# A change to a kernel

A Trainium2 kernel in raw Bass. Each change is traced through the code before it is run; then its result is given, and at the end why.

## The inputs

From the reference program:

~~~python
D_MODEL = 1024
BATCH = 1
SEQ = 256
DEPTH = 2
N_A_LAYERS = DEPTH // 2
N_B_LAYERS = DEPTH - N_A_LAYERS
D_FF = 2816
CHUNK = 128
GMLP_HALF = 2 * D_MODEL
GMLP_GROUPS = 16
GMLP_GROUP_DIM = GMLP_HALF // GMLP_GROUPS
N_HEADS = 8
QK_NOPE = 128
QK_ROPE = 64
V_DIM = 128
KV_RANK = 256
Q_RANK = 512
Q_BLOCK = 128
ROPE_THETA = 10000.0
RMS_EPS = 1e-6
LN_EPS = 1e-5
NEG_INF = -1e30
DEPTH_2 = 1
HEAD_DIM = 64
N_HEADS_FOX = 8
N_HEADS_DSA = 8
N_IDX_HEADS = 8
IDX_DIM = 64
TOPK_MAX = 256
N_BUCKETS = 32
MAX_DISTANCE = 128
EPS = 1e-6
NEG_INF_2 = -1e30
FOX_W = N_HEADS_FOX * HEAD_DIM
DSA_W = N_HEADS_DSA * HEAD_DIM
IDX_Q_W = N_IDX_HEADS * IDX_DIM
IN_SPLITS = (FOX_W, FOX_W, FOX_W, N_HEADS_FOX,
             DSA_W, HEAD_DIM, HEAD_DIM,
             IDX_Q_W, IDX_DIM, N_IDX_HEADS,
             D_MODEL, D_MODEL)
IN_WIDTH = 3 * FOX_W + N_HEADS_FOX + DSA_W + 2 * HEAD_DIM + IDX_Q_W + IDX_DIM + N_IDX_HEADS + 2 * D_MODEL
_drawn_inputs = setup_inputs
def setup_inputs(seed=0):
    out = dict(first_inputs(seed))
    for name, value in second_inputs(seed + 1).items():
        if name != "x":
            out[name + "_2"] = value
    return out
def setup_inputs(seed=0):
    import zlib
    import numpy as np
    out = dict(_drawn_inputs(seed))
    spreads = {}
    factors = {'ffn_post_g': 3.542,
     'mix_pre_g': 2.792,
     'gmlp_ln_g': 6.138,
     'gmlp_ln_b': 6.276,
     'gmlp_b_s': 4.107,
     'kv_norm_g': 4.412,
     'kv_a_norm_g': 4.65,
     'mla_q_norm_g': 8.0,
     'ffn1_norm_2': 8.0,
     'mix_norm_2': 6.732,
     'b_forget_2': 8.0,
     'fox_q_norm_2': 8.0,
     'fox_k_norm_2': 8.0,
     'dsa_q_norm_2': 8.0,
     'dsa_k_norm_2': 8.0,
     'ffn2_norm_2': 22.195,
     'rel_bias_2': 5.154}
    for name, (base, spread) in spreads.items():
        noise = np.random.default_rng([zlib.crc32(name.encode()), seed]).standard_normal(out[name].shape)
        drawn = base * np.exp(spread * noise) if base else spread * noise
        out[name] = __import__('jax').numpy.asarray(drawn.astype(out[name].dtype))
    for name, factor in factors.items():
        out[name] = (out[name] * factor).astype(out[name].dtype)
    return out
~~~

## The kernel

This version passes the check below. Parts that the changes do not touch are left out, as marked.

~~~python
import math
from contextlib import ExitStack
import numpy as np
import concourse.bass as bass
import concourse.mybir as mybir
F32 = mybir.dt.float32
F32R = mybir.dt.float32r
I32 = mybir.dt.int32
ALU = mybir.AluOpType
ACT = mybir.ActivationFunctionType
AX = mybir.AxisListType
P = 128
NB = 2
TOK = NB * P
D = 1024
KT = D // P
BANK = 512
UNIT = 1024
RAW = 5
SPLIT = 10
# ... lines 21 to 27 left out
class Signal:
    def __init__(self, nc, ctx, name, by=1):
        self.sem = ctx.enter_context(nc.semaphore(name))
        self.by, self.n, self.at, self.known = by, 0, {}, False
    def mark(self, *events):
        self.n += self.by
        for event in events:
            self.at[event] = self.n
        return self.by
    def after(self, event):
        return self.at[event] if self.known else self.at.get(event, 1)
# ... lines 39 to 42 left out
class Banks:
    def __init__(self, nc, ctx, name, n):
        self.sems = [ctx.enter_context(nc.semaphore(f"{name}{i}_emptied")) for i in range(n)]
        self.n, self.at = [0] * n, {}
    def take(self, event, place=None):
        place = sum(self.n) % len(self.n) if place is None else place
        self.at[event] = place, self.n[place]
# ... lines 50 to 52 left out
    def sem(self, event):
        return self.sems[self.place(event)]
    def former(self, event):
        return self.at.get(event, (0, 0))[1]
    def emptied(self, event):
        return self.former(event) + 1
# ... lines 59 to 61 left out
    def then_inc(self, sem, by):
        return self
    def wait_ge(self, sem, value):
        return self
# ... lines 66 to 70 left out
EMPTIES = ("silu", "h_add", "plain_add", "gelu2", "kv_out", "ql_out", "iq_small", "head_norm", "fv", "gate")
TAKES = {"mix": "mix_u", "kT": "kT", "v": "v", "qr": "qr", "qn": "qn", "att0": "att0", "att3": "att3", "index": "index",
         "cum": "cum"}
class Step:
# ... lines 75 to 82 stand in the diff
        for j, kts in units:
            self.units.append(j)
            self.pieces.append([(kt, i, c, n, bank, source or self.source, arrival or self.arrival)
                                for i, kt in enumerate(kts) for c, n, bank in cols])
        return self
    def last_unit(self, bank):
        return [j for j, ps in zip(self.units, self.pieces) if any(p[4] == bank for p in ps)][-1]
# ... lines 90 to 96 stand in the diff
        kts = w.shape[0] // P
        per = max(1, min(UNIT // width, kts))
        wv = w.rearrange("(c p) n -> p c n", p=P)
        out = []
        for k0 in range(0, kts, per):
            k1 = min(kts, k0 + per)
            self.units.append([(wv[:, k0:k1, a:b], b - a) for a, b in ranges])
            out.append((len(self.units) - 1, list(range(k0, k1))))
        return out
    def shape(self, j):
        return self.units[j][0][0].shape[1], sum(w for _, w in self.units[j])
    def step(self, work=None):
        self.steps.append(Step(work))
        return self.steps[-1]
    def pair_free(self):
        return any(c is None or c in self.emitted for c in self.holders)
# ... lines 113 to 118 left out
    def emit(self, cue):
        if cue[0] in TAKES:
            assert self.pair_free(), cue
            self.take_pair(cue, (TAKES[cue[0]], *cue[1:]))
        self.steps[-1].cues.append(cue)
        self.emitted.add(cue)
    def seen(self, *cue):
        return lambda: cue in self.emitted
    def chain(self, b, *items):
        def run():
            for item in items:
                if isinstance(item, int):
                    for _ in range(item):
                        yield
                elif callable(item):
                    while not item():
                        yield
                else:
                    while item[0] in TAKES and not self.pair_free():
                        yield
                    self.emit(item)
        self.active.append((b, run()))
    def turn(self, b=None):
        for item in list(self.active):
            if (b is None or item[0] == b) and item in self.active:
                for _ in item[1]:
                    break
                else:
                    self.active.remove(item)
    def finish(self, b=None):
        tries = 0
        while any(b is None or item[0] == b for item in self.active):
            self.step()
            self.turn(b if tries % 16 < 15 else None)
            tries += 1
            assert tries < 2000, [c for c in self.active]
    def pump(self, limit=SPLIT):
        for _ in range(limit):
            if self.n_split < len(self.units) and (self.n_split < SPLIT or self.n_used > self.n_split - SPLIT):
                self.steps[-1].after.append(self.n_split)
                self.n_split += 1
    def need(self, j):
        while self.n_split <= j:
            assert self.n_split < SPLIT or self.n_used > self.n_split - SPLIT
# ... lines 163 to 181 stand in the diff
                    self.step()
                    self.turn()
                self.take_pair((*g.name, b), g.emptied_by(b))
            for kt, _, _, _, _, _, arrival in g.pieces[i]:
# ... lines 186 to 215 left out
def gain_plan(d):
    at, plan = 0, []
# ... lines 218 to 229 left out
def build(nc, d, out):
    ctx = ExitStack()
    with ctx:
        def sb(name, shape, dt=F32, scope=None):
            return (scope or ctx).enter_context(nc.sbuf_tensor(name, shape, dt))
        ps = ctx.enter_context(nc.psum_tensor("ps", [P, 8 * BANK], F32))
# ... lines 236 to 239 left out
        work = sb("work", [P, NB, D])
        nT = (sb("nT_hi", [P, KT, TOK], F32R), sb("nT_lo", [P, KT, TOK], F32R))
# ... lines 242 to 244 left out
        stat = sb("stat", [P, NB, 64])
# ... lines 246 to 260 left out
        turned = sb("turn", [P, NB, 2, 32], F32, setup)
# ... lines 262 to 282 left out
        cT = (sb("cT_hi", [P, 2, TOK], F32R, latents), sb("cT_lo", [P, 2, TOK], F32R, latents))
        krT = sb("krT", [P, TOK], F32, latents)
        kv_nat = sb("kv_nat", [P, NB, BANK], F32, latents)
        ffn_memory(2)
        with ExitStack() as scope:
# ... lines 288 to 297 stand in the diff
        outer = ExitStack()
        oa = (sb("x_oa_hi", [P, 4, TOK], F32R, outer), sb("x_oa_lo", [P, 4, TOK], F32R, outer))
        ob = (sb("x_ob_hi", [P, 4, TOK], F32R, outer), sb("x_ob_lo", [P, 4, TOK], F32R, outer))
        with ExitStack() as scope:
            qz = sb("x_qz", [P, 8, TOK], F32, scope)
            dqz = sb("x_dqz", [P, 8, TOK], F32, scope)
# ... lines 304 to 306 left out
            fv = sb("x_fv", [P, NB, BANK], F32, scope)
            dv = sb("x_dv", [P, NB, 64], F32, scope)
            bias2 = sb("x_bias", [P, D], F32, scope)
            x_p = sb("x_p", [P, 2, D], F32, scope)
# ... lines 311 to 328 left out
        def bank(i, a=0, n=BANK):
            return ps[:, i * BANK + a:i * BANK + a + n]
        def cols(b):
            return slice(b * P, (b + 1) * P)
# ... lines 333 to 340 left out
        pairs = Banks(nc, ctx, "pair", 3)
        tbank = Banks(nc, ctx, "tbank", 2)
# ... lines 343 to 350 left out
        unit_used, turned_out, product = signal("pe_unit"), signal("pe_transposed"), signal("pe_product")
        hi_made, tanh_made, hi_out = signal("w_hi"), signal("act_tanh"), signal("act_hi_out")
        squares, act_out, exped = signal("act_squares"), signal("act_out"), signal("act_exp")
        lo_made, chain = signal("w_lo"), signal("dve_chain")
        n_lo_made = signal("dve_nT_lo")
        means, h_added, dve_out = signal("dve_means"), signal("dve_h_added"), signal("dve_out")
        roots, zeroed, ln_made = signal("pool_roots"), signal("pool_zeroed"), signal("pool_ln")
# ... lines 358 to 361 left out
        plan = Plan()
        R = row_of
        def n_arrival(stage):
            def arrival(b, kt):
                return ("nT", stage, b, kt // 4), n_lo_made.sem, n_lo_made.after(("nT", stage, b, kt // 4))
            return arrival
        def out_of(ring, *name):
            def arrival(b, kt):
# ... lines 370 to 374 left out
        def add_chain(name, post, stage):
            def items(b):
                if post:
                    first = [("post", name, b), 1, ("h_add", name, b), 1]
                    return first + ([1, *nT_items(stage, b)] if stage else [])
                return [("plain_add", name, b), 1] + (nT_items(stage, b) if stage else [])
            return items
# ... lines 382 to 392 left out
        def ffn_groups(f, planned, post, stage_next):
            slices, down = planned
# ... lines 395 to 407 left out
        groups = {}
        f_w = [ffn_plan(0, d["ffn_w_gate"][0, 0], d["ffn_w_up"][0, 0], d["ffn_w_down"][0, 0])]
        w_gmlp = [plan.weights(d["gmlp_w_in"][0], [(c, c + BANK)]) for c in (*range(2048, 4096, BANK), *range(0, 2048, BANK))]
        w_gmlp_out = plan.weights(d["gmlp_w_out"][0], [(0, D)])
# ... lines 412 to 419 stand in the diff
        f_w.append(ffn_plan(4, d["ffn1_w_gate_2"], d["ffn1_w_up_2"], d["ffn1_w_down_2"]))
        FQ, FK, FV, FF, DQ, DK, IQ, IK, GA, GB = 0, 512, 1024, 1536, 1544, 2056, 2184, 2696, 2768, 3792
        w_in = d["w_in_2"]
        w_iq = plan.weights(w_in, [(IQ, IQ + 512)])
# ... lines 424 to 431 left out
        def pipeline(chains, also=False):
            live, waiting = [], list(chains)
            while live or waiting:
                if waiting and len(live) < 2:
                    live.append(iter(waiting.pop(0)))
                plan.step()
                for c in live[::-1]:
                    for cue in c:
                        plan.emit(cue)
                        break
                    else:
                        live.remove(c)
                plan.pump()
                if also:
                    plan.turn()
# ... lines 447 to 452 stand in the diff
        plan.emit(("nT", "f0", 0, 0))
        plan.emit(("nT", "f0", 0, 1))
        plan.emit(("measure", "f0", 0))
# ... lines 456 to 510 left out
        plan.group(g, calm=True)
        ffn_groups(1, f_w[1], d["ffn_post_g"][0, 1], "kv")
        def kv_items(b):
            return [("kv_out", b), ("nT", "f2", b, 0), 1, ("nT", "f2", b, 1), 1, ("kv_square", b), 1, ("kv_norm", b), 1, ("cT", b)]
        g = Group(("kv",), nT, n_arrival("kv"), kv_items)
# ... lines 516 to 564 stand in the diff
        ffn_groups(4, f_w[4], None, "mix")
        plan.step()
        plan.emit(("mix_loads",))
        plan.emit(("q_zero", "mix"))
# ... lines 569 to 589 left out
        for name, units in w_heads:
# ... lines 591 to 596 left out
        def o_out(stage):
            def arrival(b, kt):
# ... lines 599 to 615 left out
        plan.group(g, calm=True)
# ... lines 617 to 624 left out
        def halves(q):
            return slice(q * BANK, (q + 1) * BANK)
        def h_done(name, b, q):
            event = (*group_of_add(name).name, b)
            return (pairs.sem(event), pairs.emptied(event)) if q else (h_added.sem, h_added.after((name, b)))
        def parts(j):
            a, w = plan.shape(j)
            return [t[:, j % SPLIT, 0:a * w].rearrange("p (a w) -> p a w", a=a) for t in (w_hi, w_lo)]
        def score_tiles(event, b):
# ... lines 634 to 641 stand in the diff
            def transpose(event, tiles):
                tbank.take(event)
                if tbank.former(event):
                    e.wait_ge(tbank.sem(event), tbank.former(event))
                i = 6 + tbank.place(event)
                for n, t in enumerate(tiles):
                    ins = e.transpose(bank(i, n * P, P)[0:t.shape[1], :], t, ident[0:t.shape[0], 0:t.shape[0]])
                ins.then_inc(turned_out.sem, turned_out.mark(event))
# ... lines 650 to 659 left out
            def unit(g, b, i):
# ... lines 661 to 663 left out
                two = banks_of(event)
# ... lines 665 to 667 left out
                for n, (kt, a, c, width, name, x, arrival) in enumerate(g.pieces[i]):
                    source, sem, value = arrival(b, kt)
# ... lines 670 to 675 left out
                    ins = product3(dst, (x[0][:, kt, cols(b)], x[1][:, kt, cols(b)]),
# ... lines 677 to 726 left out
            def kT_part(half_, pair):
# ... lines 728 to 733 left out
                        e.wait_ge(n_lo_made.sem, n_lo_made.after(("cT", b)))
                dst = take_pair(("kT", half_, pair))[0]
                for k in range(2):
                    c = (2 * pair + k) * 256
                    for kt in range(2):
                        ins = product3(dst[:, k * 256:(k + 1) * 256], (w[kt][0][:, 0, c:c + P], w[kt][1][:, 0, c:c + P]),
                                       (cT[0][:, kt, :], cT[1][:, kt, :]), kt == 0, kt == 1)
                ins.then_inc(product.sem, product.mark(("kT", half_, pair)))
            def v_part(half_, b):
# ... lines 743 to 745 left out
                for kt in range(2):
                    wv = [x[:, 0, :].rearrange("p (h c) -> p h c", h=4)[:, :, 128:256] for x in w[kt]]
                    ins = product3(dst, (cT[0][:, kt, cols(b)], cT[1][:, kt, cols(b)]), wv, kt == 0, kt == 1)
                events = [(j, 1) for j, _ in units] if b else []
                ins.then_inc(unit_used.sem, unit_used.mark(("v", half_, b), *events))
            def qlT_turn(b):
                e.wait_ge(dve_out.sem, dve_out.after(("ql", b)))
                transpose(("qlT", b), [q_nat[:, b, k * P:(k + 1) * P] for k in range(4)])
            def qr_part(half_, b):
# ... lines 755 to 758 left out
                if half_ == 0:
                    e.wait_ge(n_lo_made.sem, n_lo_made.after(("qlT", b)))
                dst = take_pair(("qr", half_, b))[0][:, 0:256].rearrange("p (h c) -> p h c", h=4)
                for kt in range(4):
                    wr = [x[:, 0, 0:768].rearrange("p (h c) -> p h c", h=4)[:, :, 128:192] for x in w[kt]]
                    ins = product3(dst, (qlT[0][:, kt, cols(b)], qlT[1][:, kt, cols(b)]), wr, kt == 0, kt == 3)
                ins.then_inc(product.sem, product.mark(("qr", half_, b)))
            def qn_part(half_, pair):
# ... lines 767 to 769 left out
                for k in range(2):
                    c = (2 * pair + k) * 192
                    for kt in range(4):
                        ins = product3(dst[:, k * 256:(k + 1) * 256], (w[kt][0][:, 0, c:c + P], w[kt][1][:, 0, c:c + P]),
                                       (qlT[0][:, kt, :], qlT[1][:, kt, :]), kt == 0, kt == 3)
                events = [(j, 1) for j, _ in units] if pair else []
                ins.then_inc(unit_used.sem, unit_used.mark(("qn", half_, pair), *events))
            def qr_turn(half_, b):
                e.wait_ge(pairs.sem(("qr", half_, b)), pairs.emptied(("qr", half_, b)))
# ... lines 779 to 790 stand in the diff
                        e.wait_ge(tbank.sem(("fq", k)), tbank.emptied(("fq", k)))
                        e.wait_ge(tbank.sem(("fk", k)), tbank.emptied(("fk", k)))
                        e.wait_ge(tbank.sem(("cumT", k)), tbank.emptied(("cumT", k)))
                if stage == "dsa" and (b, g) == (0, 0):
                    e.wait_ge(bias_in.sem, bias_in.all())
                    for k in range(NB):
                        e.wait_ge(tbank.sem(("dq", k)), tbank.emptied(("dq", k)))
                        e.wait_ge(tbank.sem(("ikT", k)), tbank.emptied(("ikT", k)))
                take_pair(event)
                s, nk = score_tiles(event, b)
                for k in range(4):
# ... lines 802 to 808 stand in the diff
                                       stop=True, skip_group_check=True)
                    else:
                        e.matmul(s[:, k, :], dqz[:, h_, cols(b)], dkT[:, 0:nk], start=True, stop=False, skip_group_check=True)
                        tile = (bias1, bias2)[g][:, k * TOK:(k + 1) * TOK]
# ... lines 813 to 834 stand in the diff
                    for kb in range(b + 1):
                        if stage == "mla":
                            o, v = dst[:, k * P:(k + 1) * P], m_v[:, kb, h_ * P:(h_ + 1) * P]
                        else:
                            rr, c = pair_rows(h_, k)
                            o = dst[rr, c * P:(c + 1) * P]
                            v = fv[:, kb, h_ * 64:(h_ + 1) * 64] if stage == "fox" else dv[:, kb, :]
                        ins = e.matmul(o, v, pT[:, 4 * kb + k, :], start=kb == 0, stop=kb == b, skip_group_check=True)
                ins.then_inc(product.sem, product.mark(event))
            def iq_turn(b):
                e.wait_ge(act_out.sem, act_out.after(("iq", b)))
                transpose(("iq", b), [nat[:, b, k * P:(k + 1) * P] for k in range(4)])
            def ikT_turn(b):
                e.wait_ge(dve_out.sem, dve_out.after(("dk", b)))
                transpose(("ikT", b), [small[:, b, 0:128], small[:, b, 128:256]])
            def index(b, q):
                event, nk = ("index", b, q), (b + 1) * P
                e.wait_ge(tbank.sem(("iq", b)), tbank.emptied(("iq", b)))
                for k in range(b + 1):
                    e.wait_ge(tbank.sem(("ikT", k)), tbank.emptied(("ikT", k)))
# ... lines 855 to 857 left out
                for k in range(4):
                    ins = e.matmul(s[:, k * nk:(k + 1) * nk], qz[:, 4 * q + k, cols(b)], ikT[:, 0:nk], start=True, stop=True,
                                   skip_group_check=True)
                ins.then_inc(product.sem, product.mark(event))
            def cum_part(b):
                e.wait_ge(dve_out.sem, dve_out.after(("lf", b)))
                i = take_pair(("cum", b))[0][:, 0:8]
                ins = e.matmul(i, upto, lf[:, b, :], start=True, stop=b == 0, skip_group_check=True)
                if b == 1:
                    ins = e.matmul(i, ones, lf[:, 0, :], start=False, stop=True, skip_group_check=True)
                ins.then_inc(product.sem, product.mark(("cum", b)))
            def cumT_part(b):
                e.wait_ge(pairs.sem(("cum", b)), pairs.emptied(("cum", b)))
# ... lines 871 to 888 left out
        def act_program(e):
# ... lines 890 to 974 left out
            def kv_square(b):
                e.wait_ge(pairs.sem(("kv", b)), pairs.emptied(("kv", b)))
                e.activation(work[:, b, 0:256], kv_nat[:, b, 0:256], ACT.Square, scale=1.0 / 16,
                             accum_out=stat[:, b, 12:13]).then_inc(squares.sem, squares.mark(("kv", b)))
            def cT_part(b):
                event = ("cT", b)
                e.wait_ge(turned_out.sem, turned_out.after(event))
                e.activation(krT[:, cols(b)], bank(6 + tbank.place(event), 256, P), ACT.Copy).then_inc(act_out.sem, act_out.mark(("krT", b)))
                gained_hi(event, next_gained(), 2, 0, b, cT)
            def kT_part(half_, pair):
                event, h0 = ("kT", half_, pair), 4 * half_ + 2 * pair
                e.wait_ge(product.sem, product.after(event))
                e.activation(kT[:, h0:h0 + 2, :], banks_of(event)[0].rearrange("p (h t) -> p h t", h=2),
                             ACT.Copy).then_inc(pairs.sem(event), 1)
            def ql_out(b):
                g = groups["ql",]
                e.wait_ge(roots.sem, roots.after(("r", "mla", b)))
                e.wait_ge(unit_used.sem, unit_used.after((g.units[-1], b)))
                e.activation(q_nat[:, b, :], banks_of(("ql", b))[0], ACT.Copy, scale=r_(b)).then_inc(pairs.sem(("ql", b)), 1)
                e.wait_ge(pairs.sem(("ql", b)), pairs.emptied(("ql", b)))
                e.activation(work[:, b, 0:BANK], q_nat[:, b, :], ACT.Square, scale=1.0,
                             accum_out=stat[:, b, 12:13]).then_inc(squares.sem, squares.mark(("ql", b)))
            def qlT_part(b):
                gained_hi(("qlT", b), next_gained(), 4, 0, b, qlT)
            def qn_part(half_, pair):
                event, h0 = ("qn", half_, pair), 4 * half_ + 2 * pair
                e.wait_ge(unit_used.sem, unit_used.after(event))
                e.activation(qT[:, h0:h0 + 2, :], banks_of(event)[0].rearrange("p (h t) -> p h t", h=2),
                             ACT.Copy).then_inc(pairs.sem(event), 1)
# ... lines 1004 to 1027 stand in the diff
            def att_out(stage, b, g, slot):
                event = ("att3", stage, b, g, slot)
                e.wait_ge(product.sem, product.after(event))
                if stage == "mla":
# ... lines 1032 to 1034 left out
            def iq_small(b):
                g = groups["first",]
                e.wait_ge(roots.sem, roots.after(("r", "mix", b)))
                e.wait_ge(unit_used.sem, unit_used.after((g.units[-1], b)))
                e.activation(nat[:, b, :], banks_of(("first", b))[0], ACT.Copy, scale=r_(b)).then_inc(act_out.sem, act_out.mark(("iq", b)))
                e.wait_ge(dve_out.sem, dve_out.after(("dk_raw", b)))
                e.activation(small[:, b, 256:320], small[:, b, 128:192], ACT.Square, scale=0.125,
                             accum_out=stat[:, b, 12:13]).then_inc(squares.sem, squares.mark(("dk", b)))
            def spread(event, dst, b, scale):
                src = bank(6 + tbank.place(event)).rearrange("p (c t) -> p c t", c=4)
                e.wait_ge(turned_out.sem, turned_out.after(event))
                e.activation(dst[0:64, 0::2, cols(b)], src[0:64, :, :], ACT.Copy, scale=scale)
                e.activation(dst[64:128, 1::2, cols(b)], src[64:128, :, :], ACT.Copy, scale=scale).then_inc(tbank.sem(event), 1)
            def iq_spread(b):
                if b == 0:
                    e.wait_ge(zeroed.sem, zeroed.after(("mix", 3)))
                spread(("iq", b), qz, b, 1.0)
            def ikT_part(b):
                event = ("ikT", b)
                i = 6 + tbank.place(event)
                e.wait_ge(turned_out.sem, turned_out.after(event))
# ... lines 1056 to 1063 left out
            def index(b, q):
                event, nk = ("index", b, q), (b + 1) * P
# ... lines 1066 to 1087 left out
                e.activation(fv[:, b, :], banks_of(("fv", b))[0], ACT.Copy, scale=r_(b)).then_inc(pairs.sem(("fv", b)), 1)
# ... lines 1089 to 1114 left out
        def dve_program(e):
# ... lines 1116 to 1312 left out
            def kv_norm(b):
# ... lines 1314 to 1320 left out
                e.tensor_copy(kv_nat[:, b, 256:320], work[:, b, 256:320]).then_inc(chain.sem, chain.mark())
                e.wait_ge(chain.sem, chain.n)
                e.tensor_copy(kv_nat[:, b, 320:384], kv_nat[:, b, 256:320]).then_inc(dve_out.sem, dve_out.mark(("kr", b)))
            def cT_part(b):
                event = ("cT", b)
                e.wait_ge(act_out.sem, act_out.after(("krT", b)))
                gained_split(event, 2, row_of["kv_a_norm_g"], 0, b, cT)
            def v_part(half_, b):
                event = ("v", half_, b)
                e.wait_ge(unit_used.sem, unit_used.after(event))
# ... lines 1331 to 1333 left out
            def ql_norm(b):
                e.wait_ge(roots.sem, roots.after(("ql", b)))
                e.tensor_scalar(q_nat[:, b, :], q_nat[:, b, :], stat[:, b, 14:15], None, ALU.mult).then_inc(dve_out.sem, dve_out.mark(("ql", b)))
            def qlT_part(b):
                gained_split(("qlT", b), 4, row_of["mla_q_norm_g"], 0, b, qlT)
            def qr_part(half_, b):
                event = ("qr", half_, b)
                former = ("qrT", 0, b) if half_ else ("qlT", b)
                e.wait_ge(turned_out.sem, turned_out.after(former))
                e.wait_ge(product.sem, product.after(event))
                rotate(banks_of(event)[0][:, 0:256].rearrange("p (h c) -> p h c", h=4),
                       q_nat[:, b, 0:256].rearrange("p (h c) -> p h c", h=4), q_nat[:, b, 256:384],
                       b).then_inc(pairs.sem(event), 1)
# ... lines 1347 to 1355 stand in the diff
                    m_ap = mask[:, P:2 * P] if b == 0 else mask
                m4 = m_ap.unsqueeze(1).broadcast_to([P, 4, nk])
                e.wait_ge(product.sem, product.after(event))
                if stage == "mla":
# ... lines 1360 to 1364 left out
                e.wait_ge(pairs.sem(event), pairs.emptied(event))
                e.reduce_max(mx, p, axis=AX.X).then_inc(chain.sem, chain.mark())
                e.wait_ge(chain.sem, chain.n)
                ins = e.tensor_scalar(ng, mx, -1.0, None, ALU.mult)
                if stage == "fox":
                    ins.then_inc(chain.sem, chain.mark())
                    c = cum[:, b, 4 * g:4 * g + 4]
                    e.wait_ge(chain.sem, chain.n)
                    e.tensor_tensor(mx, mx, c, ALU.add).then_inc(chain.sem, chain.mark())
                    e.wait_ge(chain.sem, chain.n)
                    ins = e.tensor_tensor(ng, c, mx, ALU.subtract)
# ... lines 1376 to 1392 stand in the diff
                if stage == "mla":
                    lo_of(event, nT, 4 * g, 4, b, pairs)
                else:
                    lo_of(event, oa if stage == "fox" else ob, 2 * g, 2, b, pairs)
            def iq_small(b):
# ... lines 1398 to 1404 left out
                e.wait_ge(unit_used.sem, unit_used.after((g.units[-1], b)))
# ... lines 1406 to 1414 left out
            def dk_part(b):
                sn = small[:, b, :]
                e.wait_ge(roots.sem, roots.after(("dk", b)))
                e.tensor_scalar(sn[:, 128:192], sn[:, 128:192], stat[:, b, 14:15], None, ALU.mult).then_inc(chain.sem, chain.mark())
# ... lines 1419 to 1528 left out
        def pool_program(e):
# ... lines 1530 to 1563 left out
            def bias_store():
                event = ("bias_rows",)
                e.wait_ge(tbank.sem(event), tbank.emptied(event))
                e.dma_start(bias_dram, biasr[:, :]).then_inc(bias_out.sem, bias_out.mark("bias"))
            def ws_load():
                e.wait_ge(unit_used.sem, unit_used.after((groups["down", 0].units[-1], 1)))
# ... lines 1570 to 1572 left out
            def ln_load(s):
                if s == 0:
                    e.wait_ge(n_lo_made.sem, n_lo_made.after(("nT", "gmlp", 1, 1)))
# ... lines 1576 to 1589 left out
                e.tensor_tensor(v, v, g_b[:, 0, :], ALU.mult).then_inc(ln_made.sem, ln_made.mark())
                settle()
                e.tensor_tensor(v, v, g_b[:, 1, :], ALU.add).then_inc(ln_made.sem, ln_made.mark((s, b)))
            def post_load_after_ln():
# ... lines 1594 to 1603 stand in the diff
                        k += 1
            def mix_loads():
                e.wait_ge(unit_used.sem, unit_used.after((groups["down", 4].units[-1], 1)))
                for g, t in ((0, bias1), (1, bias2)):
                    e.dma_start(t[:, :].rearrange("p (h s) -> p h s", h=4),
                                bass.AP(tensor=bias_dram[0].tensor, offset=4 * g * 384, ap=[[1, P], [384, 4], [1, TOK]])).then_inc(
# ... lines 1610 to 1638 left out
        def sp_program(e):
            e.dma_start(h[:, 0, :], d["x"][0, 0:P, :]).then_inc(x_in[0].sem, x_in[0].mark("x"))
            for j in range(len(plan.units)):
# ... lines 1642 to 1645 left out
                at = 0
# ... lines 1647 to 1676 left out
~~~

## The check

Each version is built for the chip and then run in the instruction-level simulator with its race detector on. The run must end, and the outputs must be finite and agree with the reference within bounds. A version can fail by a data race, a semaphore race, a deadlock, NaN or inf, wrong values, a read of memory that it has not written, or a refusal by the build. The simulator fills memory that was never written with NaN and refuses most reads of bytes that still belong to an earlier tile.

## Change 1, to the kernel above

~~~diff
--- before.py
+++ after.py
@@ -75,8 +75,9 @@
     def __init__(self, work):
         self.work, self.before, self.cues, self.after = work, [], [], []
 class Group:
-    def __init__(self, name, source, arrival, chain, lag=None):
+    def __init__(self, name, source, arrival, chain, lag=None, order=None):
         self.name, self.source, self.arrival, self.chain, self.lag = name, source, arrival, chain, lag
+        self.order = order
         self.emptied_by = lambda b: [c for c in chain(b) if isinstance(c, tuple) and c[0] in EMPTIES][0]
         self.units, self.pieces = [], []
     def add(self, units, cols, source=None, arrival=None):
@@ -90,7 +91,7 @@
 class Plan:
     def __init__(self):
         self.steps, self.active, self.emitted = [], [], set()
-        self.units, self.n_split, self.n_used = [], 0, 0
+        self.units, self.n_split, self.n_used, self.over = [], 0, 0, set()
         self.pair_of, self.holders, self.next_pair = {}, [None] * 3, 0
     def weights(self, w, ranges):
         width = sum(b - a for a, b in ranges)
@@ -163,19 +164,23 @@
             self.steps[-1].before.append(self.n_split)
             self.n_split += 1
     def used(self, units):
-        for j, _ in units:
-            assert j == self.n_used
+        self.over |= {j for j, _ in units}
+        while self.n_used in self.over:
             self.n_used += 1
     def group(self, g, calm=False):
         n = len(g.units)
         lag = n if g.lag is None else min(g.lag, n)
-        order = []
-        for i in range(n + lag):
+        order = g.order or []
+        for i in range(0 if g.order else n + lag):
             if i < n:
                 order.append((0, i))
             if i >= lag:
                 order.append((1, i - lag))
-        for b, i in order:
+        for turn in order:
+            if callable(turn):
+                turn()
+                continue
+            b, i = turn
             if i == 0:
                 self.finish(b)
                 while not self.pair_free():
@@ -288,10 +293,10 @@
             kT = sb("m_kT", [P, 8, TOK], F32, scope)
             m_v = sb("m_v", [P, NB, D], F32, scope)
             qT = sb("m_qT", [P, 8, TOK], F32, scope)
-            qrT = sb("m_qrT", [P, 8, TOK], F32, scope)
+            qrT = sb("m_qrT", [P, 4, TOK], F32, scope)
             qlT = (sb("m_ql_hi", [P, 4, TOK], F32R, scope), sb("m_ql_lo", [P, 4, TOK], F32R, scope))
             q_nat = sb("m_nat", [P, NB, BANK], F32, scope)
-            m_p = sb("m_p", [P, 2, D], F32, scope)
+            m_p = sb("m_p", [P, 3 * D], F32, scope)
         latents.close()
         ffn_memory(3)
         ffn_memory(4)
@@ -412,8 +417,8 @@
         f_w.append(ffn_plan(1, d["ffn_w_gate"][0, 1], d["ffn_w_up"][0, 1], d["ffn_w_down"][0, 1]))
         w_dkv = plan.weights(d["w_dkv"], [(0, 320)])
         f_w.append(ffn_plan(2, d["ffn_w_gate"][1, 0], d["ffn_w_up"][1, 0], d["ffn_w_down"][1, 0]))
+        w_dq = plan.weights(d["mla_w_dq"][0], [(0, BANK)])
         w_ukv = [plan.weights(d["w_ukv"], [(c, c + D)]) for c in (0, D)]
-        w_dq = plan.weights(d["mla_w_dq"][0], [(0, BANK)])
         w_uq = [plan.weights(d["mla_w_uq"][0], [(c, c + 768)]) for c in (0, 768)]
         w_o = plan.weights(d["mla_w_o"][0], [(0, D)])
         f_w.append(ffn_plan(3, d["ffn_w_gate"][1, 1], d["ffn_w_up"][1, 1], d["ffn_w_down"][1, 1]))
@@ -447,6 +452,9 @@
         att_order = ((0, 0), (0, 1), (1, 0), (1, 1))
         def att_cues(stage):
             return [[(f"att{k}", stage, b, g, n % 2) for k in range(4)] for n, (b, g) in enumerate(att_order)]
+        def att_items(stage, b, g, slot):
+            a0, a1, a2, a3 = ((f"att{k}", stage, b, g, slot) for k in range(4))
+            return [a0, 1, a1, 3 + b, a2, 1, a3]
         plan.step()
         plan.pump(3)
         plan.emit(("gain_cols", 0, n_first))
@@ -516,49 +524,48 @@
         groups["kv",] = g.add(w_dkv, [(0, 320, "C")])
         plan.group(g)
         ffn_groups(2, f_w[2], d["ffn_post_g"][1, 0], "mla")
-        plan.step()
-        plan.emit(("q_zero", "mla"))
-        for half_, units in enumerate(w_ukv):
-            plan.step()
-            plan.pump()
-            for j, _ in units:
-                plan.need(j)
-            plan.emit(("kT", half_, 0))
-            plan.emit(("kT", half_, 1))
-            for b in range(NB):
-                while ("cT", b) not in plan.emitted:
+        def fill(units, *cues):
+            def work_():
+                for cue in cues:
+                    plan.step()
+                    plan.pump()
+                    for j, _ in units:
+                        plan.need(j)
+                    while cue[0] in TAKES and not plan.pair_free():
+                        plan.step()
+                        plan.turn()
+                    plan.emit(cue)
                     plan.turn()
-                plan.emit(("v", half_, b))
-                plan.turn()
-                plan.step()
-            plan.used(units)
-        plan.pump()
+            return work_
         def ql_items(b):
             return [("ql_out", b), 1, ("ql_norm", b), 1, ("qlT", b)]
-        g = Group(("ql",), nT, n_arrival("mla"), ql_items)
+        order = [(0, i) for i in range(4)] + [fill(w_ukv[0], ("kT", 0, 0), ("kT", 0, 1))] + [(1, i) for i in range(4)]
+        g = Group(("ql",), nT, n_arrival("mla"), ql_items, order=order)
         groups["ql",] = g.add(w_dq, [(0, BANK, "Q")])
         plan.group(g)
-        plan.step()
         plan.emit(("post_load", "mla_out"))
-        plan.finish()
+        fill(w_ukv[0], ("v", 0, 0), ("v", 0, 1))()
+        plan.used(w_ukv[0])
+        fill(w_ukv[1], ("kT", 1, 0), ("kT", 1, 1), ("v", 1, 0), ("v", 1, 1))()
+        plan.used(w_ukv[1])
         for half_, units in enumerate(w_uq):
+            for b in range(NB):
+                while ("qlT", b) not in plan.emitted:
+                    plan.step()
+                    plan.turn()
+                fill(units, ("qr", half_, b))()
+            fill(units, ("qn", half_, 0), ("qn", half_, 1))()
+            plan.used(units)
+            fill([], ("qr_turn", half_, 1), ("qr_turn", half_, 0))()
+            for b in (1, 0):
+                plan.chain(2, *att_items("mla", b, half_, 2 * half_ + b))
             plan.step()
-            plan.pump()
-            for j, _ in units:
-                plan.need(j)
-            for b in range(NB):
-                plan.emit(("qr", half_, b))
-            for pair in range(2):
-                plan.emit(("qn", half_, pair))
-            for b in range(NB):
-                plan.emit(("qr_turn", half_, b))
-            plan.used(units)
-            plan.pump()
-        pipeline(att_cues("mla"))
+            plan.turn()
         def o_arrival(b, kt):
-            event = ("att3", "mla", b, kt // 4, kt // 4 % 2)
+            event = ("att3", "mla", b, kt // 4, 2 * (kt // 4) + b)
             return event, pairs.sem(event), pairs.emptied(event)
-        g = Group(("mla_out",), nT, o_arrival, add_chain("mla_out", True, "f3"), 7)
+        order = [(b, i) for i0 in (0, 4) for b in range(NB) for i in range(i0, i0 + 4)]
+        g = Group(("mla_out",), nT, o_arrival, add_chain("mla_out", True, "f3"), 4, order)
         groups["mla_out",] = g.add(w_o, [(0, BANK, "D0"), (BANK, BANK, "D1")])
         plan.group(g, calm=True)
         ffn_groups(3, f_w[3], d["ffn_post_g"][1, 1], "f4")
@@ -634,8 +641,18 @@
             nk = (b + 1) * P
             p = pairs.place(event)
             return ps[:, 2 * p * BANK:2 * p * BANK + 4 * nk].rearrange("p (h k) -> p h k", h=4), nk
-        def att_p(stage, slot, nk):
-            return (m_p if stage == "mla" else x_p)[:, slot, 0:4 * nk].rearrange("p (h k) -> p h k", h=4)
+        def att_place(stage, b, slot):
+            if stage == "mla":
+                at = 3 * BANK * (slot // 2) + BANK * b
+                return m_p[:, at:at + BANK * (b + 1)]
+            return x_p[:, slot, 0:BANK * (b + 1)]
+        def att_p(stage, b, slot):
+            return att_place(stage, b, slot).rearrange("p (h k) -> p h k", h=4)
+        def att_pT(stage, b, slot):
+            return att_place(stage, b, slot).rearrange("p (n q) -> p n q", q=P)
+        def att_stat(slot, k):
+            c0 = 16 + 16 * (slot // 2) + 4 * k
+            return stat[:, slot % 2, c0:c0 + 4]
         def pair_rows(h_, k):
             return slice(64 * (h_ % 2), 64 * (h_ % 2) + 64), k // 2
         def pe_program(e):
@@ -779,12 +796,12 @@
                 transpose(("qrT", half_, b), [q_nat[:, b, k * P:(k + 1) * P] for k in range(2)])
             def att_scores(stage, b, g, slot):
                 event = ("att0", stage, b, g, slot)
-                if stage == "mla" and (b, g) == (0, 0):
-                    e.wait_ge(pairs.sem(("kT", 1, 1)), pairs.emptied(("kT", 1, 1)))
-                    e.wait_ge(pairs.sem(("qn", 1, 1)), pairs.emptied(("qn", 1, 1)))
-                    e.wait_ge(tbank.sem(("qrT", 1, 0)), tbank.emptied(("qrT", 1, 0)))
-                    e.wait_ge(tbank.sem(("qrT", 1, 1)), tbank.emptied(("qrT", 1, 1)))
-                    for k in range(NB):
+                if stage == "mla":
+                    for pair in range(2):
+                        e.wait_ge(pairs.sem(("kT", g, pair)), pairs.emptied(("kT", g, pair)))
+                        e.wait_ge(pairs.sem(("qn", g, pair)), pairs.emptied(("qn", g, pair)))
+                    e.wait_ge(tbank.sem(("qrT", g, b)), tbank.emptied(("qrT", g, b)))
+                    for k in range(b + 1):
                         e.wait_ge(act_out.sem, act_out.after(("krT", k)))
                 if stage == "fox" and (b, g) == (0, 0):
                     for k in range(NB):
@@ -802,7 +819,8 @@
                     h_ = 4 * g + k
                     if stage == "mla":
                         e.matmul(s[:, k, :], qT[:, h_, cols(b)], kT[:, h_, 0:nk], start=True, stop=False, skip_group_check=True)
-                        ins = e.matmul(s[:, k, :], qrT[:, h_, cols(b)], krT[:, 0:nk], start=False, stop=True, skip_group_check=True)
+                        rr, c = pair_rows(h_, h_)
+                        ins = e.matmul(s[:, k, :], qrT[rr, c, cols(b)], krT[rr, 0:nk], start=False, stop=True, skip_group_check=True)
                     elif stage == "fox":
                         e.matmul(s[:, k, :], qz[:, h_, cols(b)], fkT[:, h_ // 2, 0:nk], start=True, stop=False, skip_group_check=True)
                         ins = e.matmul(s[:, k, :], ident[0:8, h_:h_ + 1].broadcast_to([8, P]), ncumT[:, 0:nk], start=False,
@@ -813,22 +831,20 @@
                         ins = e.matmul(s[:, k, :], flip, tile[:, TOK - nk:TOK], start=False, stop=True, skip_group_check=True)
                 ins.then_inc(product.sem, product.mark(event))
             def att_turn(stage, b, g, slot):
-                p = att_p(stage, slot, (b + 1) * P)
+                p = att_p(stage, b, slot)
                 e.wait_ge(dve_out.sem, dve_out.after(("p", stage, b, g)))
                 for kb in range(b + 1):
                     transpose(("pT", stage, b, g, kb), [p[:, k, kb * P:(kb + 1) * P] for k in range(4)])
             def att_values(stage, b, g, slot):
                 event = ("att3", stage, b, g, slot)
-                pT = work[:, slot, :].rearrange("p (n q) -> p n q", q=P)
+                pT = att_pT(stage, b, slot)
                 for kb in range(b + 1):
                     e.wait_ge(tbank.sem(("pT", stage, b, g, kb)), tbank.emptied(("pT", stage, b, g, kb)))
-                if (b, g) == (0, 0):
+                for k in range(b + 1):
                     if stage == "mla":
-                        for k in range(NB):
-                            e.wait_ge(pairs.sem(("v", 1, k)), pairs.emptied(("v", 1, k)))
+                        e.wait_ge(pairs.sem(("v", g, k)), pairs.emptied(("v", g, k)))
                     elif stage == "fox":
-                        for k in range(NB):
-                            e.wait_ge(pairs.sem(("fv", k)), pairs.emptied(("fv", k)))
+                        e.wait_ge(pairs.sem(("fv", k)), pairs.emptied(("fv", k)))
                 dst = take_pair(event)[0]
                 for k in range(4):
                     h_ = 4 * g + k
@@ -1004,24 +1020,18 @@
             def qr_turn(half_, b):
                 event = ("qrT", half_, b)
                 src = bank(6 + tbank.place(event), 0, 256).rearrange("p (c t) -> p c t", c=2)
-                if half_ == 0 and b == 0:
-                    e.wait_ge(zeroed.sem, zeroed.after(("mla", 1)))
                 e.wait_ge(turned_out.sem, turned_out.after(event))
-                e.activation(qrT[0:64, 4 * half_:4 * half_ + 4:2, cols(b)], src[0:64, :, :], ACT.Copy)
-                e.activation(qrT[64:128, 4 * half_ + 1:4 * half_ + 4:2, cols(b)], src[64:128, :, :],
-                             ACT.Copy).then_inc(tbank.sem(event), 1)
+                e.activation(qrT[:, 2 * half_:2 * half_ + 2, cols(b)], src, ACT.Copy).then_inc(tbank.sem(event), 1)
             def att_exp(stage, b, g, slot):
-                p = att_p(stage, slot, (b + 1) * P)
-                c0 = 16 + 16 * slot
+                p, ng, sm = att_p(stage, b, slot), att_stat(slot, 1), att_stat(slot, 2)
                 e.wait_ge(dve_out.sem, dve_out.after(("neg", stage, b, g)))
                 for k in range(4):
-                    ins = e.activation(p[:, k, :], p[:, k, :], ACT.Exp, bias=stat[:, 0, c0 + 4 + k:c0 + 5 + k],
-                                       accum_out=stat[:, 0, c0 + 8 + k:c0 + 9 + k])
+                    ins = e.activation(p[:, k, :], p[:, k, :], ACT.Exp, bias=ng[:, k:k + 1], accum_out=sm[:, k:k + 1])
                 ins.then_inc(exped.sem, exped.mark((stage, b, g)))
             def att_turn(stage, b, g, slot):
                 if b:
                     event = ("pT", stage, b, g, 1)
-                    pT = work[:, slot, :].rearrange("p (n q) -> p n q", q=P)
+                    pT = att_pT(stage, b, slot)
                     e.wait_ge(turned_out.sem, turned_out.after(event))
                     e.activation(pT[:, 4:8, :], bank(6 + tbank.place(event)).rearrange("p (k q) -> p k q", k=4),
                                  ACT.Copy).then_inc(tbank.sem(event), 1)
@@ -1347,9 +1357,7 @@
             def att_max(stage, b, g, slot):
                 event = ("att0", stage, b, g, slot)
                 s, nk = score_tiles(event, b)
-                p = att_p(stage, slot, nk)
-                c0 = 16 + 16 * slot
-                mx, ng = stat[:, 0, c0:c0 + 4], stat[:, 0, c0 + 4:c0 + 8]
+                p, mx, ng = att_p(stage, b, slot), att_stat(slot, 0), att_stat(slot, 1)
                 if stage == "dsa":
                     m_ap = sel[:, b, 0:nk]
                 else:
@@ -1376,17 +1384,15 @@
                 ins.then_inc(dve_out.sem, dve_out.mark(("neg", stage, b, g)))
             def att_norm(stage, b, g, slot):
                 nk = (b + 1) * P
-                p = att_p(stage, slot, nk)
-                c0 = 16 + 16 * slot
-                sm, ri = stat[:, 0, c0 + 8:c0 + 12], stat[:, 0, c0 + 12:c0 + 16]
+                p, sm, ri = att_p(stage, b, slot), att_stat(slot, 2), att_stat(slot, 3)
                 e.wait_ge(exped.sem, exped.after((stage, b, g)))
                 e.reciprocal(ri, sm).then_inc(chain.sem, chain.mark())
                 e.wait_ge(chain.sem, chain.n)
                 e.tensor_tensor(p, p, ri.unsqueeze(2).broadcast_to([P, 4, nk]), ALU.mult).then_inc(dve_out.sem, dve_out.mark(("p", stage, b, g)))
             def att_turn(stage, b, g, slot):
                 event = ("pT", stage, b, g, 0)
-                pT = work[:, slot, :].rearrange("p (n q) -> p n q", q=P)
-                e.wait_ge(turned_out.sem, turned_out.after(event))
+                pT = att_pT(stage, b, slot)
+                e.wait_ge(turned_out.sem, turned_out.after(("pT", stage, b, g, b)))
                 e.tensor_copy(pT[:, 0:4, :], bank(6 + tbank.place(event)).rearrange("p (k q) -> p k q", k=4)).then_inc(tbank.sem(event), 1)
             def att_out(stage, b, g, slot):
                 event = ("att3", stage, b, g, slot)
@@ -1594,10 +1600,9 @@
                 e.wait_ge(ln_made.sem, ln_made.after((3, 1)))
                 e.dma_start(post_g[:, :], d["mix_post_g"][0].partition_broadcast(P)).then_inc(post_in.sem, post_in.mark("gmlp_out"))
             def q_zero(stage):
-                f = 2 if stage == "mla" else 4
-                e.wait_ge(unit_used.sem, unit_used.after((groups["down", f].units[-1], 1)))
+                e.wait_ge(unit_used.sem, unit_used.after((groups["down", 4].units[-1], 1)))
                 k = 0
-                for t in ((qrT,) if stage == "mla" else (qz, dqz)):
+                for t in (qz, dqz):
                     for x in (t[64:128, 0::2, :], t[0:64, 1::2, :]):
                         settle()
                         e.memset(x, 0.0).then_inc(zeroed.sem, zeroed.mark((stage, k)))
~~~

### Trace

1. Hunks in order.
- `Group` gains `order`. `Plan` gains `over`, and `used` advances `n_used` over a contiguous set.
- `group` runs an explicit order that may hold callables.
- `qrT` goes from [P,8,TOK] to [P,4,TOK]; `m_p` goes from [P,2,D] to [P,3*D].
- `w_dq` is numbered before `w_ukv`.
- `att_items` is new. The mla plan is rebuilt with `fill`, chains of kind 2 and slots 0..3.
- `mla_out` uses order (0,0-3),(1,0-3),(0,4-7),(1,4-7).
- `att_place`, `att_pT` and `att_stat` place p, pT and the statistics. pT now overlays p instead of `work`.
- `att_scores` waits per half. The rope matmul contracts 64 rows.
- `att_values` waits per block. `qr_turn` on ScalarE becomes one copy.
- VectorE's `att_turn` waits for the last transpose. `q_zero` loses its mla part.

2. Space. `qrT` falls by 4·256·4 = 4096 bytes per partition and `m_p` rises by 1024·4 = 4096. The scope total is unchanged.

3. `m_p` indices. `at = 3*BANK*(slot//2)+BANK*b`, with slot = 2·half+b: slot 0 covers 0..512, slot 1 512..1536, slot 2 1536..2048, slot 3 2048..3072. These are disjoint and end exactly at 3·D. For fox and dsa the place is `x_p[:, slot, 0:512*(b+1)]`, at most 1024, inside the row.

4. Statistics. `att_stat` gives column 16+16·(slot//2)+4k, k 0..3, in row slot%2. The mla slots take columns 16..47 of both rows of [P,2,64]. The printed norm columns are 12..14, so there is no overlap. Any use of row 1 above column 15 in the index code is in left-out lines.

5. Does pT overwrite p before it has been transposed? For b=1, p holds four heads of 256 columns, and pT blocks 0..3 cover columns 0..511, which are heads 0 and 1. The second transpose still reads those heads. VectorE waits `turned_out.after(("pT", stage, b, g, b))`, the kb=1 event, and ScalarE's half waits on kb=1 as well. Matmuls complete in program order, so both transposes have finished reading. For b=0 the event is kb=0, the only one. The overlay is ordered.

6. Can that longer wait lock up the transpose banks? kb=0 and kb=1 take alternate banks of two. The kb=1 transpose waits only for its own bank's former user, which an earlier cue empties. It never waits for kb=0's emptying, so there is no cycle.

7. Fox and dsa reuse slot n%2. Can `att_max` of chain 2 overwrite the pT that chain 0's `att_values` still reads? `pipeline` holds at most two live chains, so chain 2 starts after chain 0's att3 is emitted. PE issues att3 of n=0 before att0 of n=2, and VectorE starts with `e.wait_ge(product.sem, product.after(event))` for att0. The later matmul's completion implies the earlier ones, and att3 had itself waited for its tbank copy. That closes the write-after-read.

8. Rope operands. `kv_nat` columns 320:384 are a copy of 256:320, so the transposed 128-wide tile gives `krT` the same 64 rows twice, at 0..63 and at 64..127. `src` chunk c holds local heads 2c and 2c+1, stored in chunk 2·half+c. The read is `pair_rows(h_, h_)`: rows 64·(h%2), chunk h//2. For h=5: rows 64..127, chunk 2, which is half 1 c=0 odd. Correct. Both operands start at the same partition, 0 or 64, a legal row position.

9. Row tiles in one bank. The Trainium skill's PSUM page says that two TensorE writes from different row tiles of one tiling mode collide. Between an even head's 64-row matmul and the next odd head's stands a full 128-row `start=True` matmul. The 64-row matmuls at rows 0 and 64 are therefore never neighbours. The mix of full and half tiles is not listed as a collision there. The full matmul starts each region and the half one adds on the same output columns and partitions, so the bits agree.

10. The zeros. The old code needed them because it contracted 128 rows. Now every row of `qrT` read was written: the copy covers all 128 partitions of chunks 2·half..+2, columns of b. The reader waits `tbank.sem(("qrT", g, b))`. The removed memset also waited for down 2. ScalarE's `turned_out` wait is on a PE instruction issued after those matmuls, so it covers that wait. `("mix", 3)` is still marked by the fox zeroing, k=0..3 over `qz` and `dqz`.

11. Operand waits. Scores of half g read kT heads 4g..4g+3, qT likewise, and `krT[.., 0:nk]`. The waits name kT (g,0),(g,1), qn (g,0),(g,1), qrT (g,b) and krT k≤b. Values read `m_v` columns of half g for kb≤b; the waits name v (g,k), k≤b. For fox, (0,0) waits fv 0 and (1,·) waits fv 0 and 1. Complete.

12. Weight ring. Let dq be u..u+3, ukv u+4..u+7, uq u+8..u+15, o u+16..u+23. At the kT fill, n_used is at least u if earlier units are finished, so `need(u+5)` is within ten. After dq n_used=u+4, then u+6, u+8, u+12, u+16; the matching limits u+14..u+26 stay ahead of each need. `need` after `pump` adds nothing. The final `v` b=1 and `qn` pair 1 still mark (j,1), after every other reader on PE.

13. Does `mla_out` run out of pairs? Accumulators for b=0 and b=1 hold two of three. Half 1's att0 and att3 each take one pair at a time, and the chain yields on `not self.pair_free()`. The third pair suffices. Its first four units read half 0 only. `o_arrival` returns slot 2·(kt//4)+b, the same tuple as the cue emitted with 2·half_+b. The lines that hold the group until that cue is emitted are left out.

14. `nT` reuse. Half 0's output overwrites chunks 0..3 that the ql group read. `att_out` waits for att3's product, issued after ql's last matmul. Next-stage writes for b come after (b,7), which needed both halves. Ordered.

15. `q_nat`. Half 1's rotate waits for the qrT transpose of half 0, same b. The turn order 1, 0 is only reversed, and each b has its own row.

16. Chain order. `fill` turns all chains, so ("qlT",0) may precede ("nT","mla",1,·). ScalarE's `next_gained()` is in left-out lines and any effect is not traceable.

17. Weighing. No printed line yields a fault. The riskiest new access is pT laid over p, closed by the wait on event `b` in VectorE's `att_turn`; next is the rebuilt schedule. Residual risk lies in unseen scheduler lines and in half-row matmuls sharing a bank. The forecast is that the version passes.

Verdict before the run: it passes the check (chance of passing: 72 in 100).

### Result

The version failed with a data race.

~~~text
PsumBankConflict: PSUM bank conflict (core 0): PE WRITE(ps) and the earlier PE WRITE(ps) both use PSUM bank 2, partitions 0-31, and nothing orders them: the earlier instruction is PE instruction #3667 and engine PE is only synchronized with PE instructions through #3663. PSUM collision: two Tensor Engine matmuls from different row tiles (stationary operands at SBUF partitions 0 and 64, tiling mode 64x128) write the same PSUM bank quadrant (partitions 0-127 and 0-127) without ordering. The PE array runs different row tiles of one tiling mode concurrently; on trn2 this is NRT error 1004 (PSUM_COLLISION) at 4 or more fp32 columns per matmul and silently wrong sums at 1-2 columns.
Prior Instruction I-8049 :  PE Matmult out=[dt.float32@ps_set+1024:[[4096, 128], [1, 256]]] in=[dt.float32@krT_set:[[256, 64], [1, 256]], dt.float32@m_qrT_set+128:[[1024, 64], [1, 128]]] start_tensor_calc=False stop_tensor_calc=True tile_size=(64, 128) tile_position=(0, 0) 
Current Instruction I-8051 :  PE Matmult out=[dt.float32@ps_set+1280:[[4096, 128], [1, 256]]] in=[dt.float32@krT_set+16384:[[256, 64], [1, 256]], dt.float32@m_qrT_set+65664:[[1024, 64], [1, 128]]] start_tensor_calc=False stop_tensor_calc=True tile_size=(64, 128) tile_position=(64, 0) 
~~~

## Trying a fix

The message names two rope matmuls of `att_scores` for half 0, b=1. The prior one is head 0: stationary at `m_qrT` offset 128, output at `ps` 1024, row tile (0, 0). The current one is head 1: offset 65664 = 64*1024 + 128, output at 1280, row tile (64, 0). Both outputs lie in bank 2. Change 1 set this off with `qrT[rr, c, cols(b)]`, which contracts 64 rows where 128 stood. Step 9 dismissed the collision because a 128-row matmul stands between, but that matmul carries no wait, so nothing orders the two tiles. For b=0 all four heads share one bank. A repair must make each half-row matmul wait for the completion of the previous one. A PE wait on `product` does this and keeps the compact `qrT`; separate banks per parity would change the layout that every score reader uses.

~~~diff
--- before.py
+++ after.py
@@ -821,5 +821,9 @@
                         e.matmul(s[:, k, :], qT[:, h_, cols(b)], kT[:, h_, 0:nk], start=True, stop=False, skip_group_check=True)
                         rr, c = pair_rows(h_, h_)
+                        if k:
+                            e.wait_ge(product.sem, product.n)
                         ins = e.matmul(s[:, k, :], qrT[rr, c, cols(b)], krT[rr, 0:nk], start=False, stop=True, skip_group_check=True)
+                        if k < 3:
+                            ins.then_inc(product.sem, product.mark())
                     elif stage == "fox":
                         e.matmul(s[:, k, :], qz[:, h_, cols(b)], fkT[:, h_ // 2, 0:nk], start=True, stop=False, skip_group_check=True)
~~~

Heads 0 to 2 now increment `product` on completion, and heads 1 to 3 wait for that count before their half-row matmul, so no two row tiles overlap. Head 3 carries the event's own mark, and the bank's next user waits for its emptying. The added marks shift later counts, which readers take from `product.after`. The wait needs only earlier PE work, so it cannot deadlock. The remaining risk is a later fault in the rebuilt schedule that this stop hid. Chance of passing: 77 in 100.

The patched version passed the check.

The pass bears out the cause in the simulator, though the patched version was not run on a chip. It cures the fault with slightly more order than needed: at b=1 heads 1 and 2 write different banks. "so no two row tiles overlap" holds only inside one `att_scores` call: no added wait stands between head 3 of one call and head 0 of the next, and the taking of pairs keeps their banks safe. "must make each half-row matmul wait" is too strong, since separate banks would do. That "the bank's next user waits for its emptying" rests on left-out lines of `take_pair`.

## Why change 1 failed

The deciding rule stands in the message and on the Trainium skill's PSUM page: different row tiles may not write one bank quadrant at the same time, and software must order them. Before the change each rope matmul contracted all 128 rows of the zero-padded `qrT`, so these lines had no row tiles. The skill gives error 1004 for unordered row tiles; harm on a chip from this exact sequence is unsettled.

The trace in hindsight. Step 9 went wrong. It reached the exact pair and the exact rule, then closed it with "The 64-row matmuls at rows 0 and 64 are therefore never neighbours" and "is not listed as a collision there". It took the place of a full-array matmul in the queue for an order between the two tiles. The rule asks for synchronisation by software, and the loop had no wait. The banks could be computed from `nk` and the head number.

Step 10 rightly tied the zeros to the contraction over 128 rows, but did not add that this contraction also kept row tiles out of the score banks. The statement in step 17 that "No printed line yields a fault" is false as well: the rope matmul line and the score layout are printed.

The space sum in step 2 and the slot ranges in step 3 recount correctly. Step 17 named the pT overlay as the riskiest access, and the patched version keeps it and passes.

To carry over. When matmuls take their operands from different row tiles of one tiling mode, such as 64-row slices at partitions 0 and 64, compute the PSUM bank and quadrants of each output. Where two row tiles write the same bank quadrant, put a semaphore wait between them or move one output to another bank. The check does not count a full-array matmul between them as ordering.
